# A change to a kernel

A Trainium2 kernel in raw Bass. Each change is traced through the code before it is run; then its result is given, and at the end why.

## The inputs

From the reference program:

~~~python
D_MODEL = 1024
BATCH = 1
SEQ = 256
DEPTH = 2
DEC_BATCH = 1
DEC_SEQ = 64
PAST_LEN = 512
CHUNK = 64
POOL_WINDOWS = (2, 4, 8, 16)
N_POOL_GROUPS = len(POOL_WINDOWS)
POOL_GW = D_MODEL // N_POOL_GROUPS
POOL_BUF = max(POOL_WINDOWS) - 1
WINDOW = 128
N_BACK = WINDOW // CHUNK
HEAD_DIM = 64
N_HEADS = D_MODEL // HEAD_DIM
N_KV_HEADS = 4
GROUP = N_HEADS // N_KV_HEADS
D_FF = 7 * D_MODEL // 2
N_EXPERTS = 8
TOP_K = 2
PLE_DIM = 256
EPS = 1e-6
N_A = DEPTH // 2
N_B = DEPTH - N_A
N_DENSE = (DEPTH + 1) // 2
N_MOE = DEPTH // 2
NEG = -1e30
kernel_name = 'yoco_pool_swa_sink_stream_step'
_drawn_inputs = setup_inputs
def setup_inputs(seed: int = 0) -> dict:
    key = jax.random.key(seed)
    ks = iter(jax.random.split(key, 40))
    f32 = jnp.float32
    def nrm(shape, scale=1.0):
        return jax.random.normal(next(ks), shape, f32) * scale
    kv_buf = _kv_buf_len()
    kvw = N_KV_HEADS * HEAD_DIM
    qw = N_HEADS * HEAD_DIM
    return {
        'x_prompt': nrm((BATCH, SEQ, D_MODEL)),
        'x_sample': nrm((DEC_BATCH, DEC_SEQ, D_MODEL)),
        'state_pool': nrm((N_A, DEC_BATCH, POOL_BUF, D_MODEL)),
        'cache_k': nrm((DEC_BATCH, kv_buf, N_KV_HEADS, HEAD_DIM)),
        'cache_v': nrm((DEC_BATCH, kv_buf, N_KV_HEADS, HEAD_DIM)),
        'p_prompt': nrm((DEPTH, BATCH, SEQ, PLE_DIM)),
        'p_sample': nrm((DEPTH, DEC_BATCH, DEC_SEQ, PLE_DIM)),
        'g_mix': 1.0 + nrm((DEPTH, D_MODEL), 0.05),
        'g_ffn': 1.0 + nrm((DEPTH, D_MODEL), 0.05),
        'g_ple': 1.0 + nrm((DEPTH, D_MODEL), 0.05),
        'g_kv': 1.0 + nrm((D_MODEL,), 0.05),
        'g_final': 1.0 + nrm((D_MODEL,), 0.05),
        'w_pool': nrm((N_A, N_POOL_GROUPS, POOL_GW, POOL_GW), POOL_GW ** -0.5),
        'pool_scale': 1.0 + nrm((N_A, D_MODEL), 0.1),
        'w_q': nrm((N_B, D_MODEL, qw), D_MODEL ** -0.5),
        'b_q': nrm((N_B, qw), 0.02),
        'w_k': nrm((D_MODEL, kvw), D_MODEL ** -0.5),
        'b_k': nrm((kvw,), 0.02),
        'w_v': nrm((D_MODEL, kvw), D_MODEL ** -0.5),
        'b_v': nrm((kvw,), 0.02),
        'w_o': nrm((N_B, qw, D_MODEL), qw ** -0.5),
        'sinks': nrm((N_B, N_HEADS), 0.5),
        'w1_dense': nrm((N_DENSE, D_MODEL, D_FF), D_MODEL ** -0.5),
        'w3_dense': nrm((N_DENSE, D_MODEL, D_FF), D_MODEL ** -0.5),
        'w2_dense': nrm((N_DENSE, D_FF, D_MODEL), D_FF ** -0.5),
        'w_router': nrm((N_MOE, D_MODEL, N_EXPERTS), D_MODEL ** -0.5),
        'b_router': nrm((N_MOE, N_EXPERTS), 0.01),
        'w1_moe': nrm((N_MOE, N_EXPERTS, D_MODEL, D_FF), D_MODEL ** -0.5),
        'w3_moe': nrm((N_MOE, N_EXPERTS, D_MODEL, D_FF), D_MODEL ** -0.5),
        'w2_moe': nrm((N_MOE, N_EXPERTS, D_FF, D_MODEL), D_FF ** -0.5),
        'w_ple_proj': nrm((DEPTH, PLE_DIM, D_MODEL), PLE_DIM ** -0.5),
        'w_ple_gate': nrm((DEPTH, D_MODEL, D_MODEL), D_MODEL ** -0.5),
    }
def setup_inputs(seed=0):
    import zlib
    import numpy as np
    out = dict(_drawn_inputs(seed))
    spreads = {}
    factors = {'g_ple': 2.957, 'b_q': 8.0, 'b_k': 3.053, 'sinks': 34.518, 'b_router': 4.858, 'b_v': 2.674}
    for name, (base, spread) in spreads.items():
        noise = np.random.default_rng([zlib.crc32(name.encode()), seed]).standard_normal(out[name].shape)
        drawn = base * np.exp(spread * noise) if base else spread * noise
        out[name] = __import__('jax').numpy.asarray(drawn.astype(out[name].dtype))
    for name, factor in factors.items():
        out[name] = (out[name] * factor).astype(out[name].dtype)
    return out
~~~

## The kernel

This version passes the check below. Parts that the changes do not touch are left out, as marked.

~~~python
import concourse.bass as bass
from concourse import mybir
from contextlib import ExitStack
F32 = mybir.dt.float32
F32R = mybir.dt.float32r
BF16 = mybir.dt.bfloat16
I32 = mybir.dt.int32
U32 = mybir.dt.uint32
ALU = mybir.AluOpType
ACT = mybir.ActivationFunctionType
AX = mybir.AxisListType
P = 128
D, TP, TS = 1024, 256, 64
T = TP + TS
KC = D // P
FF = 3584
FC = FF // P
NE = 8
# ... lines 19 to 29 left out
NUP = FF // 256
Q_DOWN = Q_UP + 2 * NUP
Q_PROJ = Q_DOWN + NUP
# ... lines 33 to 35 left out
Q_O = Q_Q + 4
Q_MOE = Q_O + 4
NBK = 7
SEQ = [("g", 0), ("u", 0)]
# ... lines 40 to 42 left out
NU = 2 * len(SEQ)
POS = {s: 2 * n for n, s in enumerate(SEQ)}
QBANK = (0, 2, 6, 4)
PVBANK = (7, 4)
ORD = (0, 2, 3, 4, 1, 5, 6, 7)
assert POS["d", 0] == KC
NSLOT = NU // 2 + 3
assert NU % NRAW == 0 and NU % NSPL == 0 and NRAW % NSPL == 0
RND = NU // NRAW
def build(nc, A):
    ctx = ExitStack()
    with ctx:
        def sb(name, shape, dt=F32):
            return ctx.enter_context(nc.sbuf_tensor("s_" + name, shape, dt))
        def sem(name):
            return ctx.enter_context(nc.semaphore(name))
        PS = ctx.enter_context(nc.psum_tensor("PS", [P, 8, 512], F32))
        raw = sb("raw", [P, NRAW, UNIT])
        Sh, Sl = sb("Sh", [P, NSPL, UNIT], F32R), sb("Sl", [P, NSPL, UNIT], F32R)
        NA = 3072 + 2 * T
        Ah, Al = sb("Ah", [P, NA], F32R), sb("Al", [P, NA], F32R)
        G = sb("G", [P, FC * T])
        xT = sb("xT", [P, KC, T])
# ... lines 66 to 74 left out
        ident = sb("ident", [P, P])
# ... lines 76 to 80 left out
        iota = sb("iota", [P, T])
# ... lines 82 to 89 left out
        lg = sb("lg", [P, 3, NE])
        top = sb("top", [P, 3, NE])
        topi = sb("topi", [P, 3, NE], U32)
        rt = sb("rt", [P, 3, 4])
        oh = sb("oh", [P, 3, NE])
        gate = sb("gate", [P, 3, NE])
        eq = sb("eq", [P, 3, NE])
# ... lines 97 to 108 stand in the diff
        sq3 = view(sq, 0, KC * T, KC)
        Ah3, Al3 = view(Ah, 0, KC * T, KC), view(Al, 0, KC * T, KC)
        PA = (KC * T, 3072)
        L8 = KC * LCAT
        hcat, sA, sB = view(G, 0, L8, KC), view(G, L8, L8, KC), view(G, 2 * L8, L8, KC)
        sg = view(sq, 0, 2 * T, 2)
        guT = view(G, 0, FC * T, FC)
        GUOFF = (KC * T, 0, 2 * T)
        sig, gtm, ep3 = view(G, 0, 2 * T, 2), view(G, 2 * T, 2 * T, 2), view(G, 4 * T, KC * T, KC)
        NKEY = TP + 128 + TS
        qT = view(G, 0, KC * T, KC)
        kTt = view(G, KC * T, 2 * NKEY, 2)
        vv = view(G, KC * T + 2 * NKEY, 1024, 4)
        pb0 = KC * T + 2 * NKEY + 1024
        pp = view(G, pb0, 4 * 384, 4)
        psm = view(G, pb0 + 4 * 384, 512, 2)
# ... lines 125 to 136 stand in the diff
        raw_loaded = [sem(f"raw_loaded{s}") for s in range(NRAW)]
        pool_stored, kv_stored, y_stored = sem("pool_stored"), sem("kv_stored"), sem("y_stored")
        hi_ready, lo_ready, unit_done = sem("hi_ready"), sem("lo_ready"), sem("unit_done")
        slots_freed = sem("slots_freed")
        sums_ready = sem("sums_ready")
        half_done, part_done, kv_left = sem("half_done"), sem("part_done"), sem("kv_left")
        consts, hzero, chain = sem("consts"), sem("hzero"), sem("chain")
        sq_ready, stat_done, std_ready, x_ready = sem("sq_ready"), sem("stat_done"), sem("std_ready"), sem("x_ready")
        h_ready, hh_ready, hl_ready, hcat_ready = sem("h_ready"), sem("hh_ready"), sem("hl_ready"), sem("hcat_ready")
        ph_ready, pl_ready = sem("ph_ready"), sem("pl_ready")
        silu_done, gu_ready, gh_ready, gl_ready = sem("silu_done"), sem("gu_ready"), sem("gh_ready"), sem("gl_ready")
        eple_ready, sig_ready = sem("eple_ready"), sem("sig_ready")
        k_ready, vT_ready, vt_done, v_ready, q_ready = (sem(n) for n in ("k_ready", "vT_ready", "vt_done", "v_ready", "q_ready"))
        score_done, max_ready, exp_done, p_ready = sem("score_done"), sem("max_ready"), sem("exp_done"), sem("p_ready")
        pT_done, pT_ready, pv_done, oh_ready, ol_ready = sem("pT_done"), sem("pT_ready"), sem("pv_done"), sem("oh_ready"), sem("ol_ready")
        lgT_done, lgT_ready = sem("lgT_done"), sem("lgT_ready")
# ... lines 153 to 163 stand in the diff
            def load(q, src, r=0):
                if q >= NRAW:
                    sp.wait_ge(lo_ready, r * NRAW + (q - NRAW + 1))
                if not isinstance(r, int):
                    sp.sem_inc(slots_freed, 1)
                sp.dma_start(raw[:, q % NRAW, :], src).then_inc(raw_loaded[q % NRAW], 16)
            def trunk(q):
                load(q, A["w_trunk"][q])
            def trunk_at(q, r):
                load(q, A["w_trunk"][bass.ds(r * NRAW + q, 1)].rearrange("a p n -> p (a n)"), r)
            def expert(e, n, r=0):
                load(Q_MOE + n, A["w_moe"][bass.ds(e * NU + n, 1)].rearrange("a p n -> p (a n)"), r)
            xin = A["xT"].rearrange("(k p) t -> p k t", p=P)
            for c in (0, 4):
                sp.dma_start(xT[:, c:c + 4, :], xin[:, c:c + 4, :]).then_inc(x_loaded[c // 4], 16)
            sp.dma_start(vec[:, :, :], A["vec"]).then_inc(vec_loaded, 16)
# ... lines 180 to 191 left out
            sp.wait_ge(pl_ready, 1)
            sp.dma_start(pT[:, :].rearrange("p (k t) -> p k t", k=2), A["pT"][1].rearrange("(k p) t -> p k t", p=P)).then_inc(p_loaded, 16)
            for q in range(Q_Q, Q_MOE):
                trunk(q)
            sp.wait_ge(k_ready, 2)
            sp.wait_ge(v_ready, 2)
            sp.wait_ge(cache_loaded, 32)
            sp.dma_start(A["kT_prompt"].rearrange("(a p) t -> p a t", p=P), kTt[:, :, TP - 128:TP]).then_inc(kv_stored, 16)
            sp.dma_start(A["kT_sample"].rearrange("(a p) t -> p a t", p=P), kTt[:, :, TP + 64:TP + 192]).then_inc(kv_stored, 16)
            sp.dma_start(A["v_prompt"], vv[:, 1, :]).then_inc(kv_stored, 16)
            sp.dma_start(A["v_sample"][0:64], vv[64:128, 3, :]).then_inc(kv_stored, 16)
            sp.dma_start(A["v_sample"][64:128], vv[0:64, 2, :]).then_inc(kv_stored, 16)
            for n in range(NRAW):
                expert(0, n)
            for t in range(3):
                r = TS if t == 2 else P
                sp.wait_ge(hrow_ready, 2 * t + 2)
                sp.dma_start(rows_dram[P * t:P * t + r, :], hrow[0:r, t, :]).then_inc(rows_stored, 16)
            sp.wait_ge(xrow_loaded, 16)
            sp.wait_ge(routed, 1)
            m = sp.value_load(extra[0:1, 0:1], min_val=0, max_val=2)
            with sp.Fori(0, m * NE + (NE - 1)) as i:
                for n in range(NRAW, NU):
                    expert(i % NE, n, i * RND)
                for n in range(NRAW):
                    load(Q_MOE + NU + n, A["w_moe"][bass.ds(((i + 1) % NE) * NU + n, 1)].rearrange("a p n -> p (a n)"), i * RND)
            last = m * (NE * RND) + (NE - 1) * RND
            for n in range(NRAW, NU):
# ... lines 220 to 225 stand in the diff
                sp.dma_start(yo[:, c:c + 2, :], hT[:, c:c + 2, :]).then_inc(y_stored, 16)
# ... lines 227 to 233 stand in the diff
            pool.memset(eps[:, :], EPS).then_inc(consts, 1)
            pool.memset(hcat[:, :, 0:HIST], 0.0).then_inc(hzero, 1)
            pool.dma_start(hcat[:, :, PADS - HIST:PADS], A["histT"].rearrange("(k p) t -> p k t", p=P)).then_inc(hist_loaded, 16)
# ... lines 237 to 245 stand in the diff
                               pattern=[[1, P]], channel_multiplier=-1).then_inc(consts, 1)
# ... lines 247 to 265 stand in the diff
                    pool.wait_ge(lo_ready, q)
                nc.gpsimd.tensor_tensor(Sl[:, q % NSPL, :], raw[:, q % NRAW, :], Sh[:, q % NSPL, :].bitcast(F32),
                                        ALU.subtract).then_inc(lo_ready, 1)
            lo(0)
            pool.wait_ge(hcat_ready, 4)
            src, n = hcat, 1
            for step, dst in enumerate((sA, sB, sA, sB)):
                if step:
                    pool.wait_ge(sums_ready, step)
                nc.gpsimd.tensor_tensor(dst[:, 6:KC, 2 * n - 1:], src[:, 6:KC, 2 * n - 1:], src[:, 6:KC, n - 1:LCAT - n], ALU.add).then_inc(sums_ready, 1)
                src, n = dst, 2 * n
            lo(1)
            lo(2)
            pool.wait_ge(hcat_ready, 16)
# ... lines 280 to 299 stand in the diff
            act.dma_start(sinks[:, :], A["sinks"]).then_inc(small_loaded, 16)
# ... lines 301 to 306 stand in the diff
                    act.wait_ge(unit_done, r * NRAW + (q - NSPL + 1))
                for o in (0, UNIT // 2):
                    nc.scalar.activation(Sh[:, q % NSPL, o:o + UNIT // 2], raw[:, q % NRAW, o:o + UNIT // 2], ACT.Copy).then_inc(hi_ready, 1)
            tables = [0]
            def table(f):
                tables[0] += 1
                nc.scalar.activation(spare[:, tables[0]:tables[0] + 1], eps[:, :], f)
            def squares(k, c0, c1):
                for c in range(c0, c1):
                    act.wait_ge(x_ready, KC * (k - 1) + c + 1)
                    nc.scalar.activation(sq3[:, c, :], xT[:, c, :], ACT.Square).then_inc(sq_ready, 1)
            def root(k):
                act.wait_ge(stat_done, k + 1)
                nc.scalar.activation(std[:, :], PS[:, 7, 0:T], ACT.Sqrt, bias=eps[:, :], scale=1.0 / D).then_inc(std_ready, 1)
            def high_h(s, c0=0, c1=KC):
                for c in range(c0, c1):
                    act.wait_ge(h_ready, KC * (s + (s == 5)) + c + 1)
                    nc.scalar.activation(Ah3[:, c, :], hT[:, c, :], ACT.Copy).then_inc(hh_ready, 1)
            act.wait_ge(consts, 2)
            table(ACT.Sqrt)
            for c in range(KC):
                if c % 4 == 0:
                    act.wait_ge(x_loaded[c // 4], 16)
                nc.scalar.activation(sq3[:, c, :], xT[:, c, :], ACT.Square).then_inc(sq_ready, 1)
# ... lines 331 to 340 left out
            def silu(r, b):
                act.wait_ge(unit_done, r * 6 + (Q_UP + 2 * b + 1))
# ... lines 343 to 345 left out
            def high_gu(d, src):
                o = GUOFF[d % 3]
                nc.scalar.activation(view(Ah, o, 2 * T), src, ACT.Copy).then_inc(gh_ready, 1)
# ... lines 349 to 360 left out
            act.wait_ge(unit_done, Q_DOWN)
            high_gu(1, G[:, 2 * T:4 * T])
            with act.Fori(0, 2) as i:
                for d in range(2, 8):
                    act.wait_ge(unit_done, i * 6 + (Q_DOWN + d - 2))
                    high_gu(d, G[:, bass.ds(i * (12 * T) + 2 * T * d, 2 * T)])
                    hi(Q_DOWN + d, i)
            hi(Q_PROJ)
            hi(Q_PROJ + 1)
            table(ACT.Sqrt)
            act.wait_ge(p_loaded, 16)
            nc.scalar.activation(view(Ah, PA[0], 2 * T), pT[:, :], ACT.Copy).then_inc(ph_ready, 1)
            def gate_phase(layer, k, s, q, r, ahead):
                def embedding(n):
                    if n < KC - 1:
                        act.wait_ge(part_done, 7 * (15 + layer) + n + 1)
                    else:
# ... lines 378 to 384 stand in the diff
                    hi(q + 2, r)
# ... lines 386 to 392 stand in the diff
                    for c in (2 * u, 2 * u + 1):
                        if c % 2:
                            act.wait_ge(unit_done, r * NRAW + (q + 2 + u))
                        else:
                            act.wait_ge(half_done, 12 * layer + u + 1)
                        if c >= 2:
                            act.wait_ge(x_ready, KC * k + c - 1)
# ... lines 400 to 422 left out
            def query(u):
                for c in (2 * u, 2 * u + 1):
                    if c % 2:
                        act.wait_ge(unit_done, Q_Q + u + 1)
# ... lines 427 to 430 left out
            def exps(j):
# ... lines 432 to 441 left out
                nc.scalar.activation(psm[:, j % 2, 0:192].rearrange("p (b n) -> p b n", b=2), PS[:, b0:b0 + 2, 384:480], ACT.Exp,
                                     scale=0.125, bias=neg[:, 4:5], accum_out=acc[:, 4:5])
                nc.scalar.activation(st[:, o + 20:o + 25], st[:, o + 10:o + 15], ACT.Exp).then_inc(exp_done, 1)
            def high_o(j):
                act.wait_ge(pv_done, j + 1)
                nc.scalar.activation(Ah3[:, j, :], PS[:, PVBANK[j % 2], 0:T], ACT.Copy).then_inc(oh_ready, 1)
# ... lines 448 to 454 left out
            for j in range(KC):
# ... lines 456 to 459 left out
                for n in range(2):
                    act.wait_ge(pT_done, 2 * j + n + 1)
                    nc.scalar.activation(pTr[:, 2 * (j % 2) + n, :], PS[:, 5 + n, :], ACT.Copy).then_inc(pT_ready, 1)
# ... lines 463 to 475 left out
            for n in range(6):
# ... lines 477 to 482 left out
                nc.scalar.activation(hrow[0:r, t, 512 * half:512 * half + 512], PS[0:r, 2 + n, :], ACT.Copy).then_inc(hrow_ready, 1)
            table(ACT.Silu)
            def high_x(hf, count):
                act.wait_ge(gath_done, count)
                nc.scalar.activation(view(Ah, 512 * hf, 512), PS[:, 1 + 3 * hf, :], ACT.Copy).then_inc(xh_ready, 1)
# ... lines 488 to 491 left out
            nc.scalar.activation(view(Ah, PA[1], 2 * T), pT[:, :], ACT.Copy).then_inc(ph_ready, 1)
            act.wait_ge(routed, 1)
            m = act.value_load(extra[0:1, 0:1], min_val=0, max_val=2)
            with act.Fori(0, m * NE + NE) as i:
                def high_t(b):
                    act.wait_ge(t_done, i * NBK + (b + 1))
                    nc.scalar.activation(view(Ah, 1024 + 512 * (b % 2), 512), PS[:, 0, :], ACT.Copy).then_inc(th_ready, 1)
                for n in range(NU):
                    kind, b = SEQ[n // 2]
                    if n % 2 and kind == "g":
                        act.wait_ge(unit_done, i * NU + (Q_MOE + n + 1))
                        nc.scalar.activation(sgm[:, b % 2, :], PS[:, 2 + 2 * (b % 2), :], ACT.Silu).then_inc(msilu_done, 1)
                    if n % 2 == 0 and kind == "u" and b:
                        high_t(b - 1)
                    if n == NU - 4:
                        high_t(NBK - 1)
                        high_x(0, i * 2 + 3)
# ... lines 509 to 517 stand in the diff
            gate_phase(1, 5, 5, Q_MOE + NU, end, False)
        @block.tensor
        def _(pe):
            def mm(out, w, m, start, stop, **kw):
                return nc.tensor.matmul(out, w, m, start=start, stop=stop, **kw)
            def mm3(out, wh, wl, xh, xl, start, stop, **kw):
                mm(out, wh, xh, start, False, **kw)
                mm(out, wh, xl, False, False, **kw)
                return mm(out, wl, xh, False, stop, **kw)
# ... lines 527 to 535 left out
            pe.wait_ge(consts, NCONST)
# ... lines 537 to 543 left out
            for c in range(KC):
# ... lines 545 to 548 left out
                last.then_inc(unit_done if c == KC - 1 else part_done, 1)
            pe.wait_ge(x_ready, 1)
            norm(1)
            def up_unit(j, r=0):
# ... lines 553 to 560 left out
                last.then_inc(unit_done, 1)
            def chunk_by_chunk(q, banks, s, left=None):
# ... lines 563 to 571 left out
                last.then_inc(unit_done, len(banks))
# ... lines 573 to 580 left out
            def down_unit(d, r=0):
# ... lines 582 to 585 left out
                for c in range(KC):
# ... lines 587 to 591 left out
                    last.then_inc(unit_done if c == KC - 1 else part_done, 1)
            down_unit(0)
            down_unit(1)
            with pe.Fori(0, 2) as i:
                for d in range(2, 8):
                    down_unit(d, i)
            def embed(layer, q, r, chunks):
                wh, wl = unit(q, 2, r)
# ... lines 600 to 613 stand in the diff
                        pe.wait_ge(eple_ready, KC * layer + ORD.index(2 * u + f) + 1)
                        dense(PS[:, 2 * u + f, 0:T], wh, wl, f, Ah3, Al3, (hl_ready, KC * s)).then_inc(unit_done if f else half_done, 1)
                pe.wait_ge(sig_ready, KC * (layer + 1))
                norm(k + 1)
            gate_phase(0, 2, 2, Q_PROJ, 0)
            pe.wait_ge(std_ready, 4)
            chunk_by_chunk(Q_K, (4, 6), 3, kv_left)
            def scores(j):
                a, b0 = j // 4, 2 * (j % 2)
                for b in range(2):
                    bank, o = b0 + b, 64 * b
                    mm(PS[:, bank, 0:384], identb[:, :], mask[:, :], True, False, skip_group_check=True)
# ... lines 626 to 633 left out
            for u in range(4):
# ... lines 635 to 644 left out
                for f in range(2):
                    dense(PS[:, QBANK[u] + f, 0:T], wh, wl, f, Ah3, Al3, (hl_ready, 4 * KC)).then_inc(unit_done if f else half_done, 1)
# ... lines 647 to 665 left out
            def outputs(j):
# ... lines 667 to 670 left out
                for b in range(2):
                    o, h, bank = 64 * b, 2 * (j % 2) + b, PVBANK[j % 2]
# ... lines 673 to 687 left out
            for u in range(4):
                wh, wl = unit(Q_O + u, KC)
                if u >= 2:
                    pe.wait_ge(x_ready, 3 * KC + 2 * u - 2)
                for f in range(2):
                    dense(PS[:, 2 * (u % 2) + f, 0:T], wh, wl, f, Ah3, Al3, (ol_ready, 0)).then_inc(unit_done if f else half_done, 1)
# ... lines 694 to 719 left out
            def gather(count):
                pe.wait_ge(xrow_loaded, count * 16)
                for hf in range(2):
                    for c in range(4):
                        last = nc.tensor.transpose(PS[:, 1 + 3 * hf, P * c:P * c + P], xrow[:, 512 * hf + P * c:512 * hf + P * c + P], ident[:, :])
                    last.then_inc(gath_done, 1)
            def slot_info():
                for t in range(3):
                    last = mm(PS[:, 1, 0:2], Pm[:, t, :], tg[:, t, :], t == 0, t == 2)
                last.then_inc(slots_done, 1)
# ... lines 730 to 761 stand in the diff
                def transposes(b):
                    pe.wait_ge(gum_ready, i * NBK + (b + 2))
                    pe.wait_ge(tl_ready, i * NBK + (b + 1))
                    for q in range(4):
                        last = nc.tensor.transpose(PS[:, 0, P * q:P * q + P], gum[:, b % 2, P * q:P * q + P], ident[:, :])
                    last.then_inc(t_done, 1)
# ... lines 768 to 777 stand in the diff
                                       b == 0 and h == 0 and f == 0, b == NBK - 1 and h == 1 and f == 1)
                    last.then_inc(unit_done, 1)
                for kind, b in SEQ:
                    if kind == "u" and b:
                        transposes(b - 1)
                    if POS[kind, b] == NU - 4:
                        gather(i + 2)
                        transposes(NBK - 1)
                    for h in range(2):
                        if POS[kind, b] + h == NSLOT:
                            pe.wait_ge(P_ready, i + 2)
                            slot_info()
                        if kind == "d":
                            down(b, h)
                        else:
# ... lines 793 to 809 stand in the diff
            links = [0]
            def link(ins):
                links[0] += 1
                ins.then_inc(chain, 1)
                v.wait_ge(chain, links[0])
            def lo(q, r=0):
                for half in range(2):
                    v.wait_ge(hi_ready, r * (2 * NRAW) + (2 * q + half + 1))
                    o = half * (UNIT // 2)
                    last = nc.vector.tensor_tensor(Sl[:, q % NSPL, o:o + UNIT // 2], raw[:, q % NRAW, o:o + UNIT // 2],
                                                   Sh[:, q % NSPL, o:o + UNIT // 2].bitcast(F32), ALU.subtract)
                last.then_inc(lo_ready, 1)
            def low(out, x, high, done):
                return nc.vector.tensor_tensor(out, x, high.bitcast(F32), ALU.subtract).then_inc(done, 1)
            def norm(k):
                v.wait_ge(std_ready, k + 1)
# ... lines 826 to 829 left out
            def scaled(g, s=None, left=False):
                for c in range(KC):
                    if left and c < KC - 1:
                        v.wait_ge(kv_left, c + 1)
                    elif left:
                        v.wait_ge(unit_done, Q_V + 1)
                    nc.vector.scalar_tensor_tensor(out=hT[:, c, :], in0=xT[:, c, :], scalar=vec[:, g, c:c + 1], in1=rstd[:, :],
                                                   op0=ALU.mult, op1=ALU.mult).then_inc(h_ready, 1)
                    if s is not None and c:
                        low_h(s, c - 1)
                if s is not None:
                    low_h(s, KC - 1)
# ... lines 842 to 849 stand in the diff
            v.wait_ge(vec_loaded, 16)
            norm(0)
            v.wait_ge(hzero, 1)
            v.wait_ge(hist_loaded, 16)
            def normed(g):
                for c in (2 * g, 2 * g + 1):
                    for a, b, o in ((0, TP, PADP), (TP, T, PADS)):
                        nc.vector.scalar_tensor_tensor(out=hcat[:, c, o:o + b - a], in0=xT[:, c, a:b], scalar=vec[:, G_MIX0, c:c + 1],
                                                       in1=rstd[:, a:b], op0=ALU.mult, op1=ALU.mult).then_inc(hcat_ready, 1)
# ... lines 859 to 882 left out
            for c in range(KC):
                if c < KC - 1:
                    v.wait_ge(part_done, c + 1)
                else:
                    v.wait_ge(unit_done, Q_POOL + 1)
                nc.vector.scalar_tensor_tensor(out=xT[:, c, :], in0=PS[:, 7 - c, 0:T], scalar=vec[:, POOL_SC, c:c + 1],
                                               in1=xT[:, c, :], op0=ALU.mult, op1=ALU.add).then_inc(x_ready, 1)
# ... lines 890 to 894 left out
            def glu_dense(r, b, out):
                v.wait_ge(silu_done, r * 6 + (2 * b + 4))
                v.wait_ge(unit_done, r * 6 + (Q_UP + 2 * b + 2))
                for f in range(2):
                    nc.vector.tensor_tensor(out(f), sg[:, f, :], PS[:, 2 + f, 0:T], ALU.mult).then_inc(gu_ready, 1)
# ... lines 900 to 924 left out
            for c in range(KC):
# ... lines 926 to 929 left out
                nc.vector.tensor_tensor(xT[:, c, :], xT[:, c, :], PS[:, 7 - c, 0:T], ALU.add).then_inc(x_ready, 1)
            def gate_phase(layer, k, s, g, q, r, ahead):
# ... lines 932 to 936 left out
                for c in range(KC):
                    v.wait_ge(eple_ready, KC * layer + ORD.index(c) + 1)
                    v.wait_ge(sig_ready, KC * layer + c + 1)
                    link(nc.vector.tensor_tensor(gtm[:, c % 2, :], sig[:, c % 2, :], ep3[:, c, :], ALU.mult))
                    nc.vector.tensor_tensor(xT[:, c, :], xT[:, c, :], gtm[:, c % 2, :], ALU.add).then_inc(x_ready, 1)
# ... lines 942 to 952 left out
            nc.vector.tensor_copy(vv[0:TS, 2, :], PS[0:TS, 5, 0:256]).then_inc(v_ready, 1)
# ... lines 954 to 957 left out
            def maxima(j):
# ... lines 959 to 966 left out
                nc.vector.tensor_tensor(ds_, sinks[:, 5 * j:5 * j + 5], mx, ALU.subtract).then_inc(max_ready, 1)
            def probabilities(j):
# ... lines 969 to 974 left out
                for h in range(2):
                    nc.vector.tensor_scalar(pp[:, b0 + h, 0:256], pp[:, b0 + h, 0:256], acc[:, h:h + 1], None, ALU.mult)
                    nc.vector.tensor_scalar(pp[:, b0 + h, 256:384], pp[:, b0 + h, 256:384], acc[:, 2 + h:3 + h], None, ALU.mult).then_inc(p_ready, 1)
# ... lines 978 to 993 left out
            for u in range(4):
                for c in (2 * u, 2 * u + 1):
                    if c % 2:
                        v.wait_ge(unit_done, Q_O + u + 1)
                    else:
                        v.wait_ge(half_done, 9 + u)
                    nc.vector.tensor_tensor(xT[:, c, :], xT[:, c, :], PS[:, c % 4, 0:T], ALU.add).then_inc(x_ready, 1)
                if u < 2:
# ... lines 1002 to 1008 stand in the diff
            for t in range(3):
                last = nc.vector.max(top[:, t, :], lg[:, t, :])
            link(last)
            for t in range(3):
                last = nc.vector.max_index(topi[:, t, :], top[:, t, :], lg[:, t, :])
            link(last)
            nc.vector.tensor_tensor(rt[:, :, 0], top[:, :, 1], top[:, :, 0], ALU.subtract).then_inc(top_ready, 1)
            link(nc.vector.tensor_copy(rt[:, :, 2:4], topi[:, :, 0:2]))
            numbers = iota[:, None, 0:NE].broadcast_to([P, 3, NE])
# ... lines 1018 to 1022 left out
            nc.vector.tensor_tensor(sel[:, :, :], eq[:, :, :], valid[:, :, :], ALU.mult).then_inc(sel_ready, 1)
# ... lines 1024 to 1033 left out
            nc.vector.tensor_scalar(posm[:, :, :], posm[:, :, :], -1.0, None, ALU.add).then_inc(stepped, 1)
            most = nc.vector.reduce_max(cnt[0:1, 0:1], PS[0:1, 1, 24:32], AX.X)
            def one_hots(e, steps):
                v.wait_ge(stepped, steps)
                for t in range(3):
                    nc.vector.tensor_scalar(Pm[:, t, :], iota[:, 0:P], posm[:, t, bass.ds(e, 1)], None, ALU.is_equal)
                nc.vector.tensor_copy(tg[:, :, 1:2], gate[:, :, bass.ds(e, 1)]).then_inc(P_ready, 1)
                v.wait_ge(P_ready, steps)
                nc.vector.tensor_scalar(posm[:, :, bass.ds(e, 1)], posm[:, :, bass.ds(e, 1)], float(-P), None, ALU.add).then_inc(stepped, 1)
            def low_x(hf, count):
                v.wait_ge(xh_ready, count)
                low(view(Al, 512 * hf, 512), PS[:, 1 + 3 * hf, :], view(Ah, 512 * hf, 512), xl_ready)
# ... lines 1046 to 1055 stand in the diff
            link(nc.vector.tensor_scalar(cnt[0:1, 2:3], cnt[0:1, 0:1], float(2 * P), None, ALU.is_gt))
            link(nc.vector.tensor_tensor(cnt[0:1, 3:4], cnt[0:1, 1:2], cnt[0:1, 2:3], ALU.add))
# ... lines 1058 to 1073 stand in the diff
                    o = 1024 + 512 * (b % 2)
# ... lines 1075 to 1085 stand in the diff
                        nc.vector.tensor_tensor(gum[:, b % 2, :], sgm[:, b % 2, :], PS[:, 3 + 2 * (b % 2), :], ALU.mult).then_inc(gum_ready, 1)
                    if n % 2 == 0 and kind == "u" and b:
# ... lines 1088 to 1114 stand in the diff
def kernel(**inputs):
    import numpy as np
    import concourse.bacc as bacc
    from concourse.bass_utils import run_bass_kernel_spmd as run
    a = {k: np.asarray(x) for k, x in inputs.items()}
# ... lines 1120 to 1142 left out
    for n in range(NU):
        kind, b = SEQ[n // 2]
# ... lines 1145 to 1186 left out
~~~

## The check

Each version is built for the chip and then run in the instruction-level simulator with its race detector on. The run must end, and the outputs must be finite and agree with the reference within bounds. A version can fail by a data race, a semaphore race, a deadlock, NaN or inf, wrong values, a read of memory that it has not written, or a refusal by the build. The simulator fills memory that was never written with NaN and refuses most reads of bytes that still belong to an earlier tile. The race detector takes semaphore waits and drains, with what follows from them, as order. Queue order serves between TensorE's matmuls and transposes, except in the row-tile case below; on another engine it does not order a compute instruction's write after an earlier compute instruction's read, whatever the distance. It also counts as data races, when nothing orders them, two engines on one PSUM bank and 32-partition quadrant, reads included; two matmuls from different row tiles of one tiling mode into one bank and quadrant; and two Pool instructions in which different Q7 cores both read or both write the same 16 partitions, the cores being counted from each operand's start partition. A wait on an engine's compute instruction covers its earlier compute instructions. Most reads of SBUF or PSUM bytes last written under another tensor's name are refused, padding included.

## Change 1, to the kernel above

~~~diff
--- before.py
+++ after.py
@@ -97,12 +97,13 @@
         sel = sb("sel", [P, 3, NE], BF16)
         posm = sb("posm", [P, 3, NE])
         tg = sb("tg", [P, 3, 2])
-        si, sn = sb("si", [P, 2]), sb("sn", [P, 2])
-        ix = sb("ix", [P, 1], U32)
+        sn, gs = sb("sn", [P, 2]), sb("gs", [P, 1])
+        ix, ixn, ixs = sb("ix", [P, 1], U32), sb("ixn", [P, 1], U32), sb("ixs", [P, 1], U32)
+        empty, slot = sb("empty", [P, 1]), sb("slot", [P, 1])
+        y_dram = nc.dram_tensor("y_dram", (T + P, D), F32, kind="Internal").ap()
         rows_dram = nc.dram_tensor("rows_dram", (T, D), F32, kind="Internal").ap()
         cnt = sb("cnt", [1, 4])
         extra = sb("extra", [1, 1], I32)
-        PT = sb("PT", [P, T], F32R)
         def view(t, a, n, k=None):
             v = t[:, a:a + n]
             return v if k is None else v.rearrange("p (k n) -> p k n", k=k)
@@ -125,12 +126,13 @@
         vT = view(sq, 0, 2 * T, 2)
         pTr = view(sq, 0, 2048, 4)
         hrow = view(G, pb0, 3 * D, 3)
-        xrow = view(G, pb0 + 3 * D, D)
+        xrow = view(G, FC * T - D, D)
+        yrow = view(G, pb0 - 640, D)
+        yback = view(G, FC * T - 4 * D, 3 * D, 3)
         sgm, gum = view(G, 0, 1024, 2), view(G, 1024, 1024, 2)
         Pm = view(G, 2048, 384, 3)
         xgh, xgl = view(Ah, 0, KC * P, KC), view(Al, 0, KC * P, KC)
         gth, gtl = view(Ah, 1024, 1024, 8), view(Al, 1024, 1024, 8)
-        ysh, ysl = view(Ah, 2048, 1024), view(Al, 2048, 1024)
         x_loaded = [sem("x_loaded0"), sem("x_loaded1")]
         vec_loaded, small_loaded, hist_loaded, p_loaded, cache_loaded = (sem(n) for n in (
             "vec_loaded", "small_loaded", "hist_loaded", "p_loaded", "cache_loaded"))
@@ -153,11 +155,12 @@
         lg_done, top_ready, gexp_ready, sel_ready, pos_done, routed = (sem(n) for n in (
             "lg_done", "top_ready", "gexp_ready", "sel_ready", "pos_done", "routed"))
         hrow_done, hrow_ready = sem("hrow_done"), sem("hrow_ready")
+        ixs_ready, ixn_ready, empty_ready = sem("ixs_ready"), sem("ixn_ready"), sem("empty_ready")
         rows_stored, xrow_loaded, ix_ready, sn_ready, fetch_begun = sem("rows_stored"), sem("xrow_loaded"), sem("ix_ready"), sem("sn_ready"), sem("fetch_begun")
         msilu_done, gum_ready, t_done, th_ready, tl_ready = (sem(n) for n in ("msilu_done", "gum_ready", "t_done", "th_ready", "tl_ready"))
-        P_ready, gath_done, xh_ready, xl_ready, slots_done, si_ready, PT_ready = (sem(n) for n in (
-            "P_ready", "gath_done", "xh_ready", "xl_ready", "slots_done", "si_ready", "PT_ready"))
-        scat_done, y_added, yh_ready, yl_ready, stepped = (sem(n) for n in ("scat_done", "y_added", "yh_ready", "yl_ready", "stepped"))
+        P_ready, gath_done, xh_ready, xl_ready, slots_done, gs_ready = (sem(n) for n in (
+            "P_ready", "gath_done", "xh_ready", "xl_ready", "slots_done", "gs_ready"))
+        y_ready, y_summed, y_back, yT_done, stepped = (sem(n) for n in ("y_ready", "y_summed", "y_back", "yT_done", "stepped"))
         block = ctx.enter_context(nc.Block())
         @block.sync
         def _(sp):
@@ -220,6 +223,10 @@
                 expert(NE - 1, n, last)
             for n in range(5):
                 load(Q_MOE + NU + n, A["w_trunk"][Q_MOE + n], last)
+            sp.wait_ge(y_summed, m * (16 * NE) + (64 + 16 * NE))
+            for t in range(3):
+                r = TS if t == 2 else P
+                sp.dma_start(yback[0:r, t, :], y_dram[P * t:P * t + r, :]).then_inc(y_back, 16)
             yo = A["yT"].rearrange("(k p) t -> p k t", p=P)
             for c in range(0, KC, 2):
                 sp.wait_ge(h_ready, 7 * KC + c + 2)
@@ -227,7 +234,7 @@
             sp.wait_ge(pool_stored, 32)
             sp.wait_ge(kv_stored, 80)
             sp.wait_ge(y_stored, 64)
-        NCONST = 16
+        NCONST = 17
         @block.gpsimd
         def _(pool):
             pool.memset(ones[:, :], 1.0).then_inc(consts, 1)
@@ -237,9 +244,11 @@
             pool.iota(iota_i[:, :], pattern=[[1, 16]], base=1, channel_multiplier=0).then_inc(consts, 1)
             pool.iota(iota[:, :], pattern=[[1, T]], base=0, channel_multiplier=0,
                       allow_small_or_imprecise_dtypes=True).then_inc(consts, 1)
-            pool.iota(tg[:, :, 0], pattern=[[P, 3]], base=0, channel_multiplier=1,
+            pool.iota(slot[:, :], pattern=[[0, 1]], base=0, channel_multiplier=1,
                       allow_small_or_imprecise_dtypes=True).then_inc(consts, 1)
-            pool.wait_ge(consts, 5)
+            pool.iota(tg[:, :, 0], pattern=[[P, 3]], base=-T, channel_multiplier=1,
+                      allow_small_or_imprecise_dtypes=True).then_inc(consts, 1)
+            pool.wait_ge(consts, 6)
             pool.affine_select(out=ident[:, :], in_=ones[:, :], compare_op=ALU.is_equal, fill=0.0, base=0,
                                pattern=[[-1, P]], channel_multiplier=1).then_inc(consts, 1)
             pool.affine_select(out=tri[:, :], in_=ones[:, :], compare_op=ALU.is_gt, fill=0.0, base=0,
@@ -247,19 +256,18 @@
             pool.memset(mask[:, :], 0.0).then_inc(consts, 1)
             pool.memset(valid[:, :, :], 1.0).then_inc(consts, 1)
             pool.memset(onesb[:, :], 1.0).then_inc(consts, 1)
-            pool.wait_ge(consts, 10)
+            pool.wait_ge(consts, 11)
             pool.tensor_copy(identb[:, :], ident[:, :]).then_inc(consts, 1)
             pool.tensor_copy(trib[:, :], tri[:, :]).then_inc(consts, 1)
-            pool.wait_ge(consts, 12)
+            pool.wait_ge(consts, 13)
             pool.memset(valid[TS:P, 2, :], 0.0).then_inc(consts, 1)
-            pool.wait_ge(consts, 13)
+            pool.wait_ge(consts, 14)
             pool.memset(mask[0:64, 192:256], NEG).then_inc(consts, 1)
-            pool.wait_ge(consts, 14)
+            pool.wait_ge(consts, 15)
             pool.memset(mask[64:128, 0:64], NEG).then_inc(consts, 1)
-            pool.wait_ge(consts, 15)
+            pool.wait_ge(consts, 16)
             pool.memset(mask[0:64, 320:384], NEG).then_inc(consts, 1)
-            for z in (lg[:, :, :], PT[:, :].bitcast(F32)):
-                pool.memset(z, 0.0).then_inc(consts, 1)
+            pool.memset(lg[:, :, :], 0.0).then_inc(consts, 1)
             def lo(q):
                 pool.wait_ge(hi_ready, 2 * q + 2)
                 if q:
@@ -280,20 +288,30 @@
             for name, a in (("poolT_prompt", PADP + TP - HIST), ("poolT_sample", PADS + TS - HIST)):
                 pool.dma_start(A[name].rearrange("(k p) t -> p k t", p=P), hcat[:, :, a:a + HIST]).then_inc(pool_stored, 16)
             lo(Q_GATE + 1)
-            pool.wait_ge(unit_done, Q_MOE)
-            for z in (ysh, ysl):
-                pool.memset(z.bitcast(F32), 0.0).then_inc(consts, 1)
+            pool.wait_ge(unit_done, Q_PROJ + 1)
+            pool.memset(xrow, 0.0).then_inc(consts, 1)
+            pool.wait_ge(consts, NCONST + 2)
+            for t in range(4):
+                r = TS if t == 2 else P
+                a = P * t - (P - TS if t == 3 else 0)
+                pool.dma_start(y_dram[a:a + r, :], xrow[0:r, :]).then_inc(y_summed, 16)
             def gather_rows(count):
                 pool.wait_ge(ix_ready, count)
                 pool.sem_inc(fetch_begun, 1)
                 pool.indirect_dma_start(xrow, None, rows_dram, bass.IndirectOffsetOnAxis(ix[:, 0:1], 0)).then_inc(xrow_loaded, 16)
             pool.wait_ge(rows_stored, 48)
+            pool.wait_ge(y_summed, 64)
             gather_rows(1)
             pool.wait_ge(routed, 1)
             m = pool.value_load(extra[0:1, 0:1], min_val=0, max_val=2)
             with pool.Fori(0, m * NE + NE) as i:
                 pool.wait_ge(gath_done, i * 2 + 2)
                 gather_rows(i + 2)
+                pool.wait_ge(ixs_ready, i + 1)
+                pool.wait_ge(y_ready, i * 2 + 4)
+                pool.sem_inc(fetch_begun, 1)
+                pool.indirect_dma_start(y_dram, bass.IndirectOffsetOnAxis(ixs[:, 0:1], 0), yrow, None,
+                                        compute_op=ALU.add).then_inc(y_summed, 16)
         @block.scalar
         def _(act):
             act.dma_start(br[:, :], A["br"]).then_inc(small_loaded, 16)
@@ -301,6 +319,7 @@
             act.dma_start(wr[:, :, :], A["w_router"].rearrange("(k p) n -> p k n", p=P)).then_inc(small_loaded, 16)
             act.dma_start(pT[:, :].rearrange("p (k t) -> p k t", k=2), A["pT"][0].rearrange("(k p) t -> p k t", p=P)).then_inc(p_loaded, 16)
             act.sem_inc(silu_done, 2)
+            act.sem_inc(y_ready, 2)
             def hi(q, r=0):
                 act.wait_ge(raw_loaded[q % NRAW], r * 16 + 16 * (q // NRAW + 1))
                 if q >= NSPL:
@@ -378,7 +397,7 @@
                         act.wait_ge(unit_done, r * NRAW + (q + 1))
                     nc.scalar.activation(ep3[:, ORD[n], :], PS[:, ORD[n], 0:T], ACT.Copy).then_inc(eple_ready, 1)
                 if layer:
-                    for n in range(4):
+                    for n in range(KC):
                         embedding(n)
                 squares(k, 0, KC)
                 if ahead:
@@ -386,7 +405,7 @@
                 root(k)
                 for c in range(KC):
                     high_h(s, c, c + 1)
-                    if c >= 4 * layer:
+                    if not layer:
                         embedding(c)
                 hi(q + 3, r)
                 for u in range(4):
@@ -509,9 +528,11 @@
                         high_x(1, i * 2 + 4)
                     if n == NU - 1:
                         act.wait_ge(unit_done, i * NU + (Q_MOE + NU))
+                        act.wait_ge(gs_ready, i + 1)
+                        act.wait_ge(y_summed, i * 16 + 64)
                         for hf in range(2):
-                            nc.scalar.activation(ysh[:, 512 * hf:512 * hf + 512], PS[:, 6 + hf, :], ACT.Copy,
-                                                 scale=si[:, 1:2]).then_inc(yh_ready, 1)
+                            nc.scalar.activation(yrow[:, 512 * hf:512 * hf + 512], PS[:, 6 + hf, :], ACT.Copy,
+                                                 scale=gs[:, 0:1]).then_inc(y_ready, 1)
                     hi(Q_MOE + n + NSPL, i * RND)
             end = m * (NE * RND) + (NE - 1) * RND
             table(ACT.Sqrt)
@@ -600,14 +621,15 @@
                 pe.wait_ge(pl_ready, layer + 1)
                 pAh, pAl = (view(x, PA[layer], 2 * T, 2) for x in (Ah, Al))
                 for c in chunks:
-                    if c == KC - 1:
-                        pe.wait_ge(std_ready, 3 * layer + 3)
+                    if c == KC - 1 and not layer:
+                        pe.wait_ge(std_ready, 3)
                     for i in range(2):
                         last = mm3(PS[:, c, 0:T], wh[:, i, P * c:P * c + P], wl[:, i, P * c:P * c + P], pAh[:, i, :], pAl[:, i, :], i == 0, i == 1)
                     last.then_inc(unit_done if c == KC - 1 else part_done, 1)
             def gate_phase(layer, k, s, q, r):
                 norm(k)
-                embed(layer, q, r, ORD[4 * layer:])
+                if not layer:
+                    embed(layer, q, r, ORD)
                 for u in range(4):
                     wh, wl = unit(q + 1 + u, KC, r)
                     for f in range(2):
@@ -730,32 +752,18 @@
             pe.wait_ge(P_ready, 1)
             slot_info()
             gather(1)
-            def scatter(c, bank=1):
-                mm(PS[:, bank, 0:T], ysh[:, P * c:P * c + P], PT[:, :], True, False)
-                mm(PS[:, bank, 0:T], ysl[:, P * c:P * c + P], PT[:, :], False, True).then_inc(scat_done, 1)
             pe.wait_ge(routed, 1)
             m = pe.value_load(extra[0:1, 0:1], min_val=0, max_val=2)
             with pe.Fori(0, m * NE + NE) as i:
-                def scatter_next(c):
-                    if c == 0:
-                        pe.wait_ge(yl_ready, i * 2 + 2)
-                        pe.wait_ge(PT_ready, i + 1)
-                    else:
-                        pe.wait_ge(y_added, i * KC + c)
-                    scatter(c)
                 def up(kind, b, h):
                     n = POS[kind, b] + h
                     bank = 2 + 2 * (b % 2) + (kind == "u")
                     if kind == "g" and b == 0:
                         pe.wait_ge(xl_ready, i * 2 + (h + 1))
-                    if kind == "u" and b == 1 and h == 0:
-                        pe.wait_ge(si_ready, i + 1)
                     if kind == "g" and b != 1 and h == 0:
                         pe.wait_ge(gum_ready, i * NBK + (b + 1 if b == 0 else b))
                     wh, wl = unit(Q_MOE + n, 4, i * RND)
                     for k in range(4):
-                        if 1 <= n < KC and k == 3:
-                            scatter_next(n - 1)
                         last = mm3(PS[:, bank, :], xgh[:, 4 * h + k, :], xgl[:, 4 * h + k, :], wh[:, k, :], wl[:, k, :],
                                    h == 0 and k == 0, h == 1 and k == 3)
                     last.then_inc(unit_done, 1)
@@ -768,10 +776,10 @@
                 def down(b, h):
                     if h == 0:
                         pe.wait_ge(tl_ready, i * NBK + (b + 2))
+                    if b == 0 and h == 0:
+                        pe.wait_ge(y_ready, i * 2 + 2)
                     wh, wl = unit(Q_MOE + POS["d", b] + h, 2, i * RND)
                     for f in range(2):
-                        if (b, h, f) == (0, 0, 1):
-                            scatter_next(KC - 1)
                         for hf in range(2):
                             j = 4 * (b % 2) + 2 * h + f
                             last = mm3(PS[:, 6 + hf, :], gth[:, j, :], gtl[:, j, :], wh[:, f, 512 * hf:512 * hf + 512], wl[:, f, 512 * hf:512 * hf + 512],
@@ -793,17 +801,19 @@
                             up(kind, b, h)
             end = m * (NE * RND) + (NE - 1) * RND
             pe.wait_ge(xl_ready, m * (2 * NE) + (2 * NE + 2))
-            embed(1, Q_MOE + NU, end, ORD[:4])
-            pe.wait_ge(PT_ready, m * NE + (NE + 1))
+            embed(1, Q_MOE + NU, end, ORD[:6])
+            pe.wait_ge(y_ready, m * (2 * NE) + (2 * NE + 2))
+            embed(1, Q_MOE + NU, end, ORD[6:])
+            pe.wait_ge(y_back, 48)
             for c in range(KC):
-                if c % 4 == 0:
-                    pe.wait_ge(yl_ready, m * (2 * NE) + (2 * NE + 1 + c // 4))
-                if c == 1:
-                    pe.wait_ge(si_ready, m * NE + (NE + 1))
-                if c >= 2:
-                    pe.wait_ge(y_added, m * (NE * KC) + (NE * KC + c - 1))
-                scatter(c, 5 if c % 2 else 1)
-            pe.wait_ge(y_added, m * (NE * KC) + (NE * KC + KC))
+                pe.wait_ge(eple_ready, KC + ORD.index(c % 7) + 1)
+                if c == 7:
+                    pe.wait_ge(x_ready, 4 * KC + 1)
+                for t in range(3):
+                    r = TS if t == 2 else P
+                    last = nc.tensor.transpose(PS[:, c % 7, P * t:P * t + r], yback[0:r, t, P * c:P * c + P], ident[0:r, 0:r])
+                last.then_inc(yT_done, 1)
+            pe.wait_ge(eple_ready, 2 * KC)
             gate_phase(1, 5, 5, Q_MOE + NU, end)
         @block.vector
         def _(v):
@@ -842,8 +852,6 @@
             v.sem_inc(gu_ready, 2)
             v.sem_inc(tl_ready, 1)
             v.sem_inc(gum_ready, 1)
-            v.sem_inc(PT_ready, 1)
-            v.sem_inc(yl_ready, 2)
             v.wait_ge(consts, NCONST)
             link(nc.vector.tensor_copy(st[:, 0:16], iota_i[:, :]))
             link(nc.vector.reciprocal(inv[:, :], st[:, 0:16]))
@@ -1002,7 +1010,7 @@
                     lo(Q_O + u + 4)
             norm(4)
             scaled(G_FFN1)
-            v.wait_ge(consts, NCONST + 4)
+            v.wait_ge(consts, NCONST + 2)
             v.wait_ge(lg_done, 1)
             nc.vector.tensor_copy(lg[:, 0:2, :], PS[:, 1, 0:2 * NE].rearrange("p (t e) -> p t e", t=2))
             link(nc.vector.tensor_copy(lg[0:TS, 2, :], PS[0:TS, 1, 2 * NE:3 * NE]))
@@ -1046,10 +1054,16 @@
             def take_slots(count):
                 v.wait_ge(slots_done, count)
                 nc.vector.tensor_copy(sn[:, :], PS[:, 1, 0:2]).then_inc(sn_ready, 1)
-                nc.vector.tensor_copy(ix[:, :], PS[:, 1, 0:1]).then_inc(ix_ready, 1)
-            def use_slots(count):
                 v.wait_ge(sn_ready, count)
-                nc.vector.tensor_copy(si[:, :], sn[:, :]).then_inc(si_ready, 1)
+                nc.vector.tensor_scalar(ix[:, :], sn[:, 0:1], float(T), float(T - 1), ALU.add, ALU.min).then_inc(ix_ready, 1)
+            def place_slots(count):
+                nc.vector.scalar_tensor_tensor(out=empty[:, :], in0=sn[:, 0:1], scalar=0.0, in1=slot[:, :],
+                                               op0=ALU.is_ge, op1=ALU.mult).then_inc(empty_ready, 1)
+                v.wait_ge(empty_ready, count)
+                nc.vector.scalar_tensor_tensor(out=ixn[:, :], in0=sn[:, 0:1], scalar=float(T), in1=empty[:, :],
+                                               op0=ALU.add, op1=ALU.add).then_inc(ixn_ready, 1)
+            def use_gates(count):
+                nc.vector.tensor_copy(gs[:, :], sn[:, 1:2]).then_inc(gs_ready, 1)
             one_hots(0, 1)
             link(most)
             nc.vector.tensor_scalar(cnt[0:1, 1:2], cnt[0:1, 0:1], float(P), None, ALU.is_gt)
@@ -1058,16 +1072,14 @@
             nc.vector.tensor_copy(extra[0:1, 0:1], cnt[0:1, 3:4]).then_inc(routed, 1)
             take_slots(1)
             lo(Q_O + 6)
+            place_slots(1)
+            use_gates(1)
             low_x(0, 1)
             low_x(1, 2)
-            use_slots(1)
             v.wait_ge(ph_ready, 2)
             low(view(Al, PA[1], 2 * T), pT[:, :], view(Ah, PA[1], 2 * T), pl_ready)
             v.wait_ge(routed, 1)
             m = v.value_load(extra[0:1, 0:1], min_val=0, max_val=2)
-            def add_back(c, count, bank=1):
-                v.wait_ge(scat_done, count)
-                nc.vector.tensor_tensor(xT[:, c, :], xT[:, c, :], PS[:, bank, 0:T], ALU.add).then_inc(y_added, 1)
             with v.Fori(0, m * NE + NE) as i:
                 def low_t(b):
                     v.wait_ge(th_ready, i * NBK + (b + 1))
@@ -1075,11 +1087,6 @@
                     low(view(Al, o, 512), PS[:, 0, :], view(Ah, o, 512), tl_ready)
                 for n in range(NU):
                     kind, b = SEQ[n // 2]
-                    if 1 <= n <= KC:
-                        add_back(n - 1, i * KC + n)
-                    if n == KC + 1:
-                        v.wait_ge(si_ready, i + 1)
-                        nc.vector.tensor_scalar(PT[:, :], iota[:, :], si[:, 0:1], None, ALU.is_equal).then_inc(PT_ready, 1)
                     if n % 2 and kind == "u":
                         v.wait_ge(msilu_done, i * NBK + (b + 1))
                         v.wait_ge(unit_done, i * NU + (Q_MOE + n + 1))
@@ -1088,27 +1095,25 @@
                         low_t(b - 1)
                     if n == NU // 2:
                         one_hots((i + 1) % NE, i + 2)
+                    if n == NSLOT - 1:
+                        v.wait_ge(ixn_ready, i + 1)
+                        v.wait_ge(y_summed, i * 16 + 64)
+                        nc.vector.tensor_copy(ixs[:, :], ixn[:, :]).then_inc(ixs_ready, 1)
                     if n == NSLOT + 1:
                         take_slots(i + 2)
+                    if n == NSLOT + 2:
+                        place_slots(i + 2)
                     if n == NU - 4:
                         low_t(NBK - 1)
                         low_x(0, i * 2 + 3)
                         low_x(1, i * 2 + 4)
                     if n == NU - 1:
-                        for hf in range(2):
-                            v.wait_ge(yh_ready, i * 2 + (hf + 1))
-                            nc.vector.scalar_tensor_tensor(out=ysl[:, 512 * hf:512 * hf + 512], in0=PS[:, 6 + hf, :], scalar=si[:, 1:2],
-                                                           in1=ysh[:, 512 * hf:512 * hf + 512].bitcast(F32), op0=ALU.mult,
-                                                           op1=ALU.subtract).then_inc(yl_ready, 1)
-                        v.wait_ge(yl_ready, i * 2 + 4)
-                        use_slots(i + 2)
+                        v.wait_ge(y_ready, i * 2 + 4)
+                        use_gates(i + 2)
                     lo(Q_MOE + n + NSPL, i * RND)
-            for c in range(KC + 1):
-                if c < KC:
-                    add_back(c, m * (NE * KC) + (NE * KC + c + 1), 5 if c % 2 else 1)
-                if c:
-                    v.wait_ge(y_added, m * (NE * KC) + (NE * KC + c))
-                    v.sem_inc(x_ready, 1)
+            for c in range(KC):
+                v.wait_ge(yT_done, c + 1)
+                nc.vector.tensor_tensor(xT[:, c, :], xT[:, c, :], PS[:, c % 7, 0:T], ALU.add).then_inc(x_ready, 1)
             gate_phase(1, 5, 5, G_PLE1, Q_MOE + NU, m * (NE * RND) + (NE - 1) * RND, False)
             norm(6)
             scaled(G_FIN)
~~~

### Trace

1. The hunks in order.
- Buffers: `si`, `PT`, `ysh`, `ysl` go. `gs`, `ixn`, `ixs`, `empty`, `slot` and `y_dram` (448 rows) come. `xrow` moves, and `yrow` and `yback` are new views of G.
- Semaphores: the scatter ones go. `ixs_ready`, `ixn_ready`, `empty_ready`, `gs_ready`, `y_ready`, `y_summed`, `y_back` and `yT_done` come.
- SP: three loads of `yback` behind `y_summed`.
- Pool: `NCONST` 17, iotas for `slot` and `tg`, a zero fill of `y_dram`, and an add-scatter in the loop.
- Act: `yrow` written from banks 6 and 7, and all layer 1 embeddings placed before the squares.
- PE: scatter matmuls removed, embeddings split 6 and 2, `yback` transposed into banks `c % 7`.
- Vector: index arithmetic, and `xT` adds after the loop.

2. Constants on Pool. Two memsets, `iota_i`, `iota`, `slot` and `tg` give 6, matching `wait_ge(consts, 6)`. `ident`, `tri` give 8; `mask`, `valid`, `onesb` 11; `identb`, `trib` 13; `valid` 14; the three `mask` memsets 15, 16, 17. So `NCONST` is 17, `lg` makes 18 and `xrow` 19, which is `NCONST + 2` in both waits.

3. G in elements: FC*T = 8960, pb0 = 2560+896+1024 = 4480. `yrow` is 3840..4864, `yback` 4864..7936, `xrow` 7936..8960. `hrow` is 4480..7552, `ep3` 1280..3840, `vv` 3456..4480, `Pm` 2048..2432. The three new views are disjoint from each other and from `ep3`.

4. Does the early memset of `xrow` hit live `guT` data? Pool waits `unit_done` at `Q_PROJ + 1`, after every down unit. Those units consume the high and low splits that Act and Vector made from G, so the reads are over. Attention views end at 6528 and `hrow` at 7552, below 7936. Closed.

5. Does `yrow` hit stores still reading `vv`? The stores of `vv[:, 1, :]` (3712..3968) and of slots 2 and 3 raise `kv_stored` to 80. The old `ep3` chunk 7, 3520..3840, already overlaps the first of these. All lines of SP after the stores and of Act, PE and Vector from the expert loop to the `ep3` writes are printed and hold no `kv_stored` wait. A `kv_stored` wait for that write could therefore only sit in an omitted line before the loop. With five DMAs sharing one semaphore, of that semaphore's counts only the full 80 establishes that one has landed, by the Trainium skill's DMA page. Such a wait covers the other slots too, and `yrow` is first written inside the loop. Which line gives the order is left open; the printed lines show no fault.

6. `yrow` against `hrow` at 4480..4864: Pool waits `rows_stored, 48`, then gathers. `xrow_loaded`, PE, Act follow, so the first `yrow` write is after the row stores. The same chain covers `yback`.

7. Zero fill. The DMAs cover rows 0..127, 128..255, 256..319 and, with a = 384-64 = 320, 320..447. They raise `y_summed` to 64. Pool waits 64 before `gather_rows(1)` overwrites `xrow`.

8. Index values. `tg[:, :, 0]` is token-320, so real slots give -320..-1 and an empty slot gives 0 (or -0, also `is_ge` 0). `ix` = min(sn+320, 319), in range for 320 rows. `ixn` is the token for a real slot and 320+slot for an empty one, at most 447, inside `y_dram`. The DMA page warns that repeated destinations in one accumulating scatter lose additions; here all 128 are distinct. Empty slots carry gate 0 and land in spare rows.

9. Vector hazards on `sn`, `ixn`, `empty`, with NSLOT = 24, NU = 42. In trip i, `one_hots` runs at n=21, `ixs` is copied at 23, `take_slots(i+2)` at 25, `place_slots(i+2)` at 26. Rewriting `sn` follows reads by `use_gates(i+1)`; the own-engine wait `v.wait_ge(P_ready, steps)` at n=21 is on a later instruction and covers them. Rewriting `ixn` and `empty` follows the copy at 23; `v.wait_ge(sn_ready, count)` at 25 covers it. `empty` is read after `empty_ready`. `ix` is rewritten after `slots_done`, which PE raises after it waited `xrow_loaded` for the previous gather, so that DMA has finished reading it.

10. Bank 1: `slot_info` follows the `xl_ready` waits of the trip. The next `gather` writes bank 1 only after `xrow_loaded`, which follows `ix_ready`, which follows the `sn` read. Closed.

11. Scatter for i=0: `ixn_ready` 1 and `y_summed` 64 let Vector write `ixs`. Act waits `gs_ready` 1 and `y_summed` 64, writes two halves, and `y_ready` goes 2 to 4. Pool waits `ixs_ready` 1 and `y_ready` 4, then `y_summed` reaches 80. For i=1, both writers of `yrow` and `ixs` wait 80. For i=7, they wait 176 and the scatter ends at 192. With m=0, SP waits 64+128 = 192. Each general count agrees. Two accumulates are never in flight together. `gs` is rewritten only after `y_ready` 2i+4.

12. Can this stall? Pool in trip i issues `gather_rows(i+2)` before it waits for `y_ready`. PE at NU-4 needs that gather, which waits for `gath_done` of the previous gather and for `ix_ready` from n=25. Act's last step needs the last unit, whose low split came NSPL positions earlier. Vector at n=23 needs the scatter of trip i-1, whose inputs all finish in that trip. No cycle. The second increment of `fetch_begun` has no printed waiter.

13. Banks 6 and 7: `down(0, 0)` waits `y_ready` 2i+2, so Act has read the previous result; Vector no longer reads them. After the loop, `y_ready` 16m+18 = 2+2(8m+8) guards `ORD[6:]`, which is 6 and 7. `ORD[:6]` writes 0, 2, 3, 4, 1, 5. The final `xl_ready` 16m+18 frees banks 1 and 4, and the `gum_ready` and `tl_ready` waits freed the others.

14. Act's embeddings 0..6 take seven `part_done` increments and the eighth takes `unit_done`, in `ORD` order. `ep3` overlaps `gum` and `Pm`, whose PE readers precede these increments. Is bank 7 kept from `norm(5)`? `pe.wait_ge(eple_ready, 2 * KC)` precedes `gate_phase`, and its `embed` is skipped for layer 1, so there is no double increment.

15. Transposes. PE waits `y_back` 48, all three loads. For c=0 it waits `eple_ready` 9, for c=1 13, for c=6 15. For c=7 on bank 0 it also waits `x_ready` 33, and the four earlier phases gave 32, so Vector has read chunk 0. Column `P*t` plus row matches the token order; for t=2 both operands have 64 partitions and the output 64 columns. Vector waits `yT_done` c+1. `squares(5)` waits 32+c+1, met one for one by the new adds. The later gate matmuls need `hl_ready`, after every add.

16. SP's five final weight loads precede its `y_summed` wait, so PE never lacks weights while `yback` is awaited.

17. No fault was found. The riskiest access is the accumulating scatter from `yrow` through `ixs`; it is closed by `act.wait_ge(y_summed, i * 16 + 64)` and its twin on Vector. The remaining doubt is the order of the `vv` stores before `yrow` in step 5. The forecast is a pass.

Verdict before the run: it passes the check (chance of passing: 83 in 100).

### Result

The version passed the check. It also gave the right result on a Trainium2 chip.

## Why change 1 passed

A near version failed with a data race:

~~~text
PsumBankConflict: PSUM bank conflict (core 0): PE WRITE(PS) and the earlier Activation READ(PS) both use PSUM bank 6, partitions 0-31, and nothing orders them: the earlier instruction is Activation instruction #1189 and engine PE is only synchronized with Activation instructions through #1186.
Prior Instruction I-2123 : ACT Activation wait:S[y_summed]>=R[Activation_tmp_2120] out=[dt.float32@s_G_set+3840:[[8960, 128], [1, 512]]] in=[dt.float32@PS_set+3072:[[4096, 128], [1, 512]], 0, dt.float32@s_gs_set:[[1, 128], [1, 1]], 0] func=ActivationFunctionType.Copy  update:S[y_ready]++1
[cut]
~~~

From that version to this one:

~~~diff
--- before.py
+++ after.py
@@ -802,5 +802,7 @@
             end = m * (NE * RND) + (NE - 1) * RND
             pe.wait_ge(xl_ready, m * (2 * NE) + (2 * NE + 2))
-            embed(1, Q_MOE + NU, end, ORD)
+            embed(1, Q_MOE + NU, end, ORD[:6])
+            pe.wait_ge(y_ready, m * (2 * NE) + (2 * NE + 2))
+            embed(1, Q_MOE + NU, end, ORD[6:])
             pe.wait_ge(y_back, 48)
             for c in range(KC):
~~~

The easiest place to break is the hand-over of PSUM banks 6 and 7 after the expert loop. In the last trip Act reads `PS[:, 6 + hf, :]` into `yrow`. Inside the loop, `pe.wait_ge(y_ready, i * 2 + 2)` before `down(0, 0)` protects the previous trip's result, but the last trip has no successor to make that wait. The layer 1 embedding then writes chunks 6 and 7 into the same banks.

The split at `ORD[:6]` keeps chunks 0 to 5 early. `pe.wait_ge(y_ready, m * (2 * NE) + (2 * NE + 2))` holds 6 and 7: for m = 0 it waits for 18, the seed 2 plus 2 per trip over 8 trips.

The near version calls `embed(1, Q_MOE + NU, end, ORD)` with only the `xl_ready` wait in front. Its message names an Act Copy from `PS_set+3072` (bank 6) to `s_G_set+3840` (`yrow`), scaled by `gs`, against a PE write. PE is synchronized only through #1186, and the read is #1189. The PE write is likely chunk 6's first matmul. The deciding rule, stated by the PSUM page and the message, is that two engines on one bank and quadrant need an order. Bank 7 has the same gap; no run shows it.

The trace in hindsight. The forecast was right. Step 13 decided it: `y_ready` at 16m+18 guards chunks 6 and 7, which is what the near version lacks. Step 5 has a false phrase: "All lines of SP after the stores ... hold no `kv_stored` wait". SP ends with `sp.wait_ge(kv_stored, 80)`, after the `yT` stores, too late to order the loop's first `yrow` write. The other counts hold on recount: 17 and 19 constants, G from 3840 to 8960, `y_summed` 64 to 192, `x_ready` 33. Step 5 left open the order of the `vv` stores before `yrow`; the pass settles that doubt for the checker, though not which line gives the order.

To carry over. When work after a loop reuses PSUM banks that another engine reads in the last trip, check for a wait on that final read, because a wait placed in the next trip does not cover it. Split the reuse bank by bank only with the wait in front of the shared banks.
